# A change to a kernel

A Trainium2 kernel in raw Bass. Each change is traced through the code before it is run; then its result is given, and at the end why.

## The inputs

From the reference program:

~~~python
D_MODEL = 1024
BATCH = 1
SEQ = 256
DEPTH = 2
EPS = 1e-6
ROPE_THETA = 10000.0
MIX_WIDTH = 1024
RET_HEADS = 4
RET_HEAD_DIM = 128
RET_WIDTH = RET_HEADS * RET_HEAD_DIM
RET_CHUNK = 128
HGRN_HEADS = 4
HGRN_DK = 128
HGRN_DV = 128
HGRN_WIDTH = HGRN_HEADS * HGRN_DK
HGRN_CHUNK = 64
AB_IN = 4 * RET_WIDTH + 4 * HGRN_WIDTH
SB_HEADS = 4
SB_HEAD_DIM = 128
SB_WIDTH = SB_HEADS * SB_HEAD_DIM
DIFF_HEADS = 4
DIFF_QK_DIM = 64
DIFF_V_DIM = 128
DIFF_WIDTH = DIFF_HEADS * DIFF_V_DIM
CD_IN = 3 * SB_WIDTH + 3 * DIFF_WIDTH
Q_BLOCK = 128
N_GROUPS = 4
EXPERTS_PER_GROUP = 8
N_EXPERTS = N_GROUPS * EXPERTS_PER_GROUP
TOP_K = 2
EXPERT_FF = 512
ROW_BLOCK = 256
kernel_name = "hybrid_ret_hgrn2_stickbreak_diffattn_hiermoe"
F32 = jnp.float32
~~~

The reference program's inputs, by name, type and shape:

~~~text
x: float32 [1, 256, 1024]
positions: int32 [1, 256]
norm_mix: float32 [2, 1024]
norm_ffn: float32 [2, 1024]
w_in_ab: float32 [1, 1024, 4096]
w_out_ab: float32 [1, 1024, 1024]
ret_gnorm: float32 [1, 4, 128]
hgrn_lb_logits: float32 [3, 512]
hgrn_onorm: float32 [1, 4, 128]
w_in_cd: float32 [1, 1024, 3072]
w_out_cd: float32 [1, 1024, 1024]
diff_qnorm: float32 [1, 64]
diff_knorm: float32 [1, 64]
diff_lam_q1: float32 [1, 64]
diff_lam_k1: float32 [1, 64]
diff_lam_q2: float32 [1, 64]
diff_lam_k2: float32 [1, 64]
diff_subln: float32 [1, 128]
router_group_w: float32 [2, 1024, 4]
router_group_b: float32 [2, 4]
router_expert_w: float32 [2, 1024, 32]
router_expert_b: float32 [2, 32]
w_gate: float32 [2, 32, 1024, 512]
w_up: float32 [2, 32, 1024, 512]
w_down: float32 [2, 32, 512, 1024]
~~~

## The kernel

This version passes the check below. Parts that the changes do not touch are left out, as marked.

~~~python
from contextlib import ExitStack
import math
import numpy as np
import concourse.bass as bass
from concourse import mybir
ALU = mybir.AluOpType
ACT = mybir.ActivationFunctionType
F32 = mybir.dt.float32
I32 = mybir.dt.int32
AX = mybir.AxisListType.X
P = 128
SEQ = 256
D = 1024
LOG_EXP = "natural_log_exp_and_others"
TC = SEQ // P
KC = D // P
# ... lines 17 to 25 left out
N_EXPERTS = N_GROUPS * PER_GROUP
FF = 512
FC = FF // P
TILE = 4
SLOTS = P // TILE
QUADS = N_EXPERTS // TILE
OVER_ROUNDS = SEQ // SLOTS - 1
FIRST_CONSTS = 2 * KC + P + 96
# ... lines 34 to 44 left out
MATRICES = 3
PER_QUAD = MATRICES * TILE
QUARTERED = ((0, 0), (QUADS - 1, 2))
# ... lines 48 to 58 left out
TRI = 384
BLOCKS = ((5, 4, 0, 1, 2, 6, 3, 7), (3, 4, 0, 1, 5, 2))
OUT_ORDER = ((0, 1), (1, 0))
OUT_BANK = (4, 0)
X_BANK = (0, 4)
MIX_BANKS = ((0, 2), (6, 6))
# ... lines 65 to 67 left out
def shape_constants():
# ... lines 69 to 72 left out
    parts["gain_cols"] = np.zeros((P, 2 * KC))
# ... lines 74 to 101 left out
def build(nc, t, where, const_width, stop_after=4):
    with ExitStack() as ctx:
# ... lines 104 to 111 left out
        h = sb("h", [P, TC, KC, P])
# ... lines 113 to 116 left out
        psum = ctx.enter_context(nc.psum_tensor("psum", [P, 8, 512], F32))
        arena_w = (WIDE - 1) * UNIT
        taken = {}
        def part(who, width, shape=None, **dims):
            a = taken.get(who, 0)
            taken[who] = a + width
            assert taken[who] <= (arena_w, UNIT)[who == "last"], (who, taken)
            a += arena_w * (who == "last")
            v = wide[:, a:a + width]
            return v.rearrange(shape, **dims) if shape else v
        hT = part("last", KC * SEQ, "p (c t) -> p c t", c=KC)
        gain = part("last", D)
        def flat_pair(a):
            return a.rearrange("p a b -> p (a b)")
        def const(name):
            a, b = where[name]
            if b <= KEPT_CONSTS:
                return consts[:, a:b]
            tables, start = (masks0, KEPT_CONSTS) if b <= LAYER1_CONSTS else (masks1, LAYER1_CONSTS)
            return tables[:, a - start:b - start]
        gain_cols = const("gain_cols").rearrange("p (l c) -> p l c", l=2)
        ident, before, from_on = const("ident"), const("before"), const("from_on")
        ones = const("ones")
        sin_t, cos_t = rope[:, 0], rope[:, 1]
        qT = part("mix", 1024, "p (h t) -> p h t", h=HEADS)
        kT = part("mix", 1024, "p (h t) -> p h t", h=HEADS)
        q2T = part("mix", 1024, "p (h t) -> p h t", h=HEADS)
        k2T = part("mix", 1024, "p (h t) -> p h t", h=HEADS)
        val = part("mix", 1024, "p (c n) -> p c n", c=TC)
        val2 = part("mix", 1024, "p (c n) -> p c n", c=TC)
        st = part("mix", 2 * TRI, "p (b n) -> p b n", b=2)
        keep_mix = taken["mix"]
        cumf = part("mix", 1024, "p (h t) -> p h t", h=HEADS)
        tmp = part("mix", 1024)
        st2 = part("mix", HEADS * TRI, "p (h n) -> p h n", h=HEADS)
        by_head = lambda a: a.rearrange("p (h t) -> p h t", h=HEADS)
        h_halves = h[:, :, :, :].rearrange("p a b s -> p a (b s)")
        levels = [by_head(h_halves[:, 0, :]), by_head(h_halves[:, 1, :])]
        levels += [part("mix", 1024, "p (h t) -> p h t", h=HEADS) for _ in range(2)]
        near_q = part("last", 1024, "p (h t) -> p h t", h=HEADS)
        LAYER1_CONSTS = where["strict_add"][0]
        masks0 = part("mix", LAYER1_CONSTS - KEPT_CONSTS)
        retg = part("mix", 2 * GROUP_W, "p (a n) -> p a n", a=2)
        taken["mix1"] = keep_mix
        h_flat = h[:, :, :, :].rearrange("p a b s -> p (a b s)")
        sta = h_flat[:, 0:HEADS * TRI].rearrange("p (h n) -> p h n", h=HEADS)
        sbe = h_flat[:, HEADS * TRI:(HEADS + 1) * TRI]
        sbz = part("mix1", 2 * TRI, "p (b n) -> p b n", b=2)
        sbl = part("mix1", TRI)
        dss = part("mix1", 4 * TRI, "p (b c n) -> p b c n", b=2, c=2)
        dff = part("mix1", 2 * TRI, "p (b n) -> p b n", b=2)
        tmp1 = part("mix1", 1024)
        tmp2 = part("mix1", 1024)
        masks1 = part("mix1", const_width - LAYER1_CONSTS)
        diff_aT = part("mix1", HEADS * TRI, "p (h n) -> p h n", h=HEADS)
        sel = sb("sel", [P, TC, P])[:, :, :]
        selw = sb("selw", [P, TC, P])[:, :, :]
        spread = sb("spread", [P, TC, P])[:, :, :]
        sig = sb("sig", [P, FF])[:, :]
        y_sb = sb("y_sb", [P, D])[:, :]
        near_k = by_head(y_sb)
        rt = sb("rt", [P, 512])[:, :]
        diag = sel
        inv_row = flat_pair(selw)
        rank = sb("rank", [P, TC, N_EXPERTS + TILE])[:, :, :]
        wtab = sb("wtab", [P, TC, N_EXPERTS + TILE])[:, :, :]
        picked = sb("picked", [P, TC, N_EXPERTS])[:, :, :]
        xT = mixed[:, 0, :].rearrange("p (c s) -> p c s", c=KC)
        act_h = mixed[:, 1, 0:FF].rearrange("p (c s) -> p c s", c=FC)
        actT = mixed[:, 1, FF:2 * FF].rearrange("p (c s) -> p c s", c=FC)
        rw = sb("rw", [P, 2, KC, 36])
        rb = sb("rb", [P, 2, 36])
        gcol = sb("gcol", [P, 2, KC])
        lbt = sb("lbt", [P, 3, HEADS])
        lbw = sb("lbw", [P, 4, HEADS])
        dg = sb("dg", [P, 2, 64])
# ... lines 193 to 199 stand in the diff
                 "levels_ready", "scores_done", "st_ready", "pv_done", "sq_out", "out_used",
                 "roped", "turned", "turned_sb", "val_ready", "gate_sig", "gated", "mix_turned", "mixT_ready",
                 "out_first", "added", "finished",
                 "stick_abs", "stick_log", "stick_l", "stick_r", "stick_arg", "stick_a",
                 "diff_in", "diff_max", "diff_exp", "diff_a", "diff_turned", "diff_aT", "lam_dot", "lam_exp",
                 "logits_done", "group_max", "group_exp", "top_diff", "top_exp", "picked_ready", "ranks_done",
                 "route_ready", "norm_sq", "root_in", "root_out", "router_ready", "x_turned", "xT_first", "xT_second", "xT_third"]
        S = {n: sem(n) for n in names}
        proj_used = [sem(f"proj_used{i}") for i in range(2)]
        unit_landed = [sem(f"unit_landed{i}") for i in range(RING + WIDE)]
        over_landed = {(l, i): sem(f"over{l}_landed{i}") for l in range(2) for i in range(OVER_BUFFERS)}
        MOE_NAMES = ["sel_ready", "gathered", "xT_ready", "sig_ready", "act_ready",
                     "turned", "actT_ready", "y_ready", "spread_first", "spread_second", "round_done",
                     "turn", "used", "placed"]
        M = {l: {n: sem(f"moe{l}_{n}") for n in MOE_NAMES} for l in range(2)}
        block = ctx.enter_context(nc.Block())
        n_moe = QUADS * PER_QUAD
        in_turn = []
        for l in range(2):
            in_turn += [(l, n, p) for n, p in enumerate(PLACES_IN[l] + PLACES_OUT)]
            in_turn += [(l, UNITS_IN[l] + UNITS_OUT + u, PLACES_MOE[u % len(PLACES_MOE)]) for u in range(n_moe)]
        def unit_base(layer):
            return layer * (UNITS_IN[0] + UNITS_OUT + n_moe)
        def moe_base(layer):
            return unit_base(layer) + UNITS_IN[layer] + UNITS_OUT
        def unit_place(layer, n):
            l, m, place = in_turn[unit_base(layer) + n]
            assert (l, m) == (layer, n)
            return place
        def expert_unit(layer, u):
            return UNITS_IN[layer] + UNITS_OUT + u
        def unit_free(layer, n):
            place = unit_place(layer, n)
            return max((i + 1 for i in range(unit_base(layer) + n) if in_turn[i][2] == place), default=0)
        def unit_landings(layer, n):
            place = unit_place(layer, n)
            return 16 * sum(in_turn[i][2] == place for i in range(unit_base(layer) + n + 1))
        def last_use(layer, place):
            return max(i + 1 for i in range(unit_base(layer), moe_base(layer) + n_moe) if in_turn[i][2] == place)
        def slot(layer, n):
            place = unit_place(layer, n)
            return ring[:, place, :] if place < RING else wide[:, (place - RING) * UNIT:(place - RING + 1) * UNIT]
        def group_buffer(b):
            return ring[:, 2 * b:2 * b + 2, :].rearrange("p u (h n) -> p (u h) n", n=HALF)
        def wait_unit(eng, layer, n):
            eng.wait_ge(unit_landed[unit_place(layer, n)], unit_landings(layer, n))
        def and_wait(eng, instruction, signal, value):
            instruction.then_inc(signal, 1)
            eng.wait_ge(signal, value)
        def proj(g):
            return psum[:, 2 * (g % 2):2 * (g % 2) + 2, :]
        def wait_projected(eng, n):
            eng.wait_ge(S["unit_used"], n if n <= UNITS_IN[0] else unit_base(1) + n - UNITS_IN[0])
        def flat(a):
            return a.rearrange("p a b -> p (a b)")
        def heads(a):
            return a.rearrange("p c (h d) -> p c h d", h=HEADS)
        @block.sync
        def _(sp):
            w_in = (t["w_in_ab"], t["w_in_cd"])
            w_out = (t["w_out_ab"], t["w_out_cd"])
            def load_unit(layer, n, dst_cols, src):
                if unit_free(layer, n):
                    sp.wait_ge(S["unit_used"], unit_free(layer, n))
                sp.dma_start(dst_cols(slot(layer, n)), src).then_inc(unit_landed[unit_place(layer, n)], 16)
            def load_expert_unit(layer, u):
                quad, matrix, j = u // PER_QUAD, u // TILE % MATRICES, u % TILE
                w, rows = (("w_gate", KC), ("w_up", KC), ("w_down", FC))[matrix]
                if (quad, matrix) in QUARTERED:
                    part_ = slice(j * (rows // 4), (j + 1) * (rows // 4))
                    src = t[w][layer, quad * TILE:(quad + 1) * TILE].rearrange("e (p c) n -> p e c n", c=rows)[:, :, part_, :]
                    load_unit(layer, expert_unit(layer, u), lambda s: s.rearrange("p (e n) -> p e n", e=TILE),
                              src.rearrange("p e c n -> p e (c n)"))
                else:
                    src = t[w][layer, quad * TILE + j].rearrange("(p c) n -> p (c n)", c=rows)
                    load_unit(layer, expert_unit(layer, u), lambda s: s, src)
            def group_source(layer, quad, j):
                w, rows = (("w_gate", KC), ("w_up", KC), ("w_down", FC))[j // 2]
                part_ = slice((j % 2) * (rows // 2), (j % 2 + 1) * (rows // 2))
                src = t[w][layer, bass.ds(quad * TILE, TILE)].rearrange("e (p c) n -> p e c n", c=rows)[:, :, part_, :]
                return src.rearrange("p e c n -> p e (c n)")
            x_in = t["x"].rearrange("b (c p) d -> p (b c) d", p=P)
            sp.dma_start(x[:, 0, :], x_in[:, 0, :]).then_inc(S["x_first_landed"], 16)
            sp.dma_start(consts[:, 0:FIRST_CONSTS], t["consts"][:, 0:FIRST_CONSTS]).then_inc(S["first_landed"], 16)
            sp.dma_start(x[:, 1, :], x_in[:, 1, :]).then_inc(S["x_second_landed"], 16)
            def load_in(layer, n):
                b = BLOCKS[layer][n]
                src = w_in[layer][0].rearrange("(c p) n -> p c n", p=P)[:, :, b * 512:(b + 1) * 512]
                load_unit(layer, n, lambda s: s.rearrange("p (c n) -> p c n", c=KC), src)
            load_in(0, 0)
            with nc.allow_non_contiguous_dma("small tables"):
                sp.dma_start(pos_i[:, :], t["positions"].rearrange("b (c p) -> p (b c)", p=P)).then_inc(S["pos_landed"], 16)
                sp.dma_start(consts[:, FIRST_CONSTS:], t["consts"][:, FIRST_CONSTS:KEPT_CONSTS]).then_inc(S["consts_landed"], 16)
                sp.dma_start(lbt[:, :, :], t["hgrn_lb_logits"].rearrange("r (h p) -> p r h", p=P)).then_inc(S["lb_landed"], 16)
# ... lines 294 to 296 left out
                sp.dma_start(masks0, t["consts"][:, KEPT_CONSTS:LAYER1_CONSTS]).then_inc(S["masks0_landed"], 16)
# ... lines 298 to 314 left out
                for dst, src in small_loads:
                    sp.dma_start(dst, src).then_inc(S["small_landed"], 16)
            assert len(small_loads) == N_SMALL
            for layer in range(2):
# ... lines 319 to 321 left out
                if layer == 1:
                    sp.wait_ge(S["finished"], TC)
                    sp.dma_start(masks1, t["consts"][:, LAYER1_CONSTS:]).then_inc(S["masks_landed"], 16)
                if layer == 1:
                    sp.wait_ge(S["gain_used"], 1)
                    sp.wait_ge(S["unit_used"], last_use(0, RING + WIDE - 1))
                sp.dma_start(gain[:, :], t["norm_ffn"][layer:layer + 1, :].broadcast_to([P, D])).then_inc(S["gain_landed"], 16)
                for n in range(UNITS_OUT):
                    rows = slice(512 * OUT_ORDER[layer][n], 512 * (OUT_ORDER[layer][n] + 1))
                    src = w_out[layer][0, rows, :].rearrange("(c p) n -> p c n", p=P)
                    load_unit(layer, UNITS_IN[layer] + n, lambda s: s.rearrange("p (c n) -> p c n", c=4), src)
                mb = moe_base(layer)
                for u in range(4):
                    load_expert_unit(layer, u)
                sp.wait_ge(S["gated"], 2 * (layer + 1))
                for u in range(4, 10):
                    load_expert_unit(layer, u)
                sp.wait_ge(S["logits_done"], layer + 1)
                sp.wait_ge(S["normed"], TC * (layer + 1))
                for u in range(10, n_moe):
                    load_expert_unit(layer, u)
                sp.wait_ge(S["route_ready"], layer + 1)
                count = sp.value_load(over_i[0:1, layer:layer + 1], min_val=0, max_val=SEQ)
                with sp.If(count > SLOTS):
                    sp.wait_ge(S["unit_used"], mb + n_moe)
                    m = M[layer]
                    def over_group(n, quad, j):
                        if not (isinstance(n, int) and n == 0 and j < OVER_BUFFERS):
                            sp.wait_ge(m["used"], n * GROUPS + (j + 1 - OVER_BUFFERS))
                        sp.dma_start(group_buffer(j % OVER_BUFFERS), group_source(layer, quad, j)).then_inc(
                            over_landed[layer, j % OVER_BUFFERS], 16)
                    for j in range(GROUPS):
                        over_group(0, 0, j)
                    with sp.Fori(1, QUADS) as i:
                        for j in range(GROUPS):
                            over_group(i, i, j)
                    with sp.Fori(1, OVER_ROUNDS) as r:
                        with sp.Fori(0, QUADS) as i:
                            for j in range(GROUPS):
                                over_group(r * QUADS + i, i, j)
                    sp.wait_ge(m["used"], OVER_ROUNDS * QUADS * GROUPS)
                with sp.Else():
                    sp.nop()
            out = t["out"].rearrange("b (c p) d -> p (b c) d", p=P)
            for tc in range(TC):
                sp.wait_ge(S["finished"], TC + tc + 1)
                sp.dma_start(out[:, tc, :], x[:, tc, :]).then_inc(S["stored"], 16)
            sp.wait_ge(S["stored"], 16 * TC)
        ACC, GATE, UP, YB = 0, 4, 5, 6
        def wait_matrices(eng, layer, rnd, i, matrices):
            if isinstance(rnd, int):
                eng.wait_ge(S["unit_used"], i * PER_QUAD + (moe_base(layer) + matrices * TILE))
            else:
                eng.wait_ge(M[layer]["used"], (rnd - 1) * (QUADS * GROUPS) + i * GROUPS + 2 * matrices)
        def keep_busy(pe, times, bank, left, right):
            for _ in range(times):
                pe.matmul(psum[:, bank, 0:SEQ], left, right, start=True, stop=True, skip_group_check=True)
        def start_sums(pe, layer, banks):
            pe.wait_ge(M[layer]["y_ready"], 2)
            for b in banks:
                pe.matmul(psum[:, ACC + b, :], spread[:, 0, :], y_sb[:, 0:512], start=True, stop=False,
                          skip_group_check=True)
        def spread_back(pe, tc):
            for n in range(2):
                mm = pe.matmul(psum[:, ACC + 2 * tc + n, :], spread[:, tc, :], y_sb[:, 512 * n:512 * (n + 1)],
                               start=False, stop=False, skip_group_check=True)
            return mm
        def moe_pe(pe, layer, over, rnd):
# ... lines 390 to 402 stand in the diff
                        halfway()
                    b = (2 * matrix + j) % OVER_BUFFERS
                    pe.wait_ge(over_landed[layer, b], (((rnd - 1) * QUADS + i) * (GROUPS // OVER_BUFFERS)
                                                       + ((2 * matrix + j) // OVER_BUFFERS + 1)) * 16)
                    w = group_buffer(b).rearrange("p e (c n) -> p e c n", n=width)
                    for k in range(rows // 2):
                        c = j * (rows // 2) + k
                        for n in range(width // 512):
                            for e in range(TILE):
                                slots = slice(e * SLOTS, (e + 1) * SLOTS)
# ... lines 413 to 419 stand in the diff
                quartered = (i, matrix) in QUARTERED
                per = rows // 4
                last = (i, matrix) == (QUADS - 1, 2)
# ... lines 423 to 428 stand in the diff
                        for e in range(TILE):
                            if not quartered and c == 0 and n == 0:
                                wait_unit(pe, layer, units[e])
                            slots = slice(e * SLOTS, (e + 1) * SLOTS)
                            unit, at = (units[c // per], (e * per + c % per) * width) if quartered else (units[e], c * width)
                            mm = pe.matmul(psum[slots, out + n, :], inp[:, c, slots],
                                           slot(layer, unit)[:, at + 512 * n:at + 512 * (n + 1)],
                                           start=c == 0, stop=c == rows - 1)
                            if not quartered and c == rows - 1 and n == width // 512 - 1:
                                mm.then_inc(S["unit_used"], 1)
                    if quartered and (c + 1) % per == 0:
                        mm.then_inc(S["unit_used"], 1)
            pe.wait_ge(m["sel_ready"], n17 + 1)
            if over:
# ... lines 443 to 459 stand in the diff
                pe.wait_ge(m["act_ready"], n16 + i + 1)
                for c in range(FC):
                    pe.transpose(psum[:, GATE, c * P:(c + 1) * P], act_h[:, c, :], ident)
                for tc in range(TC):
                    mm = pe.transpose(psum[:, UP, tc * P:(tc + 1) * P], selw[:, tc, :], ident)
                mm.then_inc(m["turned"], 1)
                pe.wait_ge(m["actT_ready"], n16 + i + 1)
                pe.wait_ge(m["xT_ready"], (n17 + i) * 2 + 4)
                matrix(i, 2, YB, actT, FC, D)
            if over:
                with pe.Fori(0, QUADS) as i:
                    quad(i)
            else:
                for i in range(QUADS):
# ... lines 474 to 501 stand in the diff
                keep_gathered(i + (n17 + 2))
                act.wait_ge(m["turned"], n16 + i + 1)
                nc.scalar.copy(actT, psum[:, GATE, :].rearrange("p (c s) -> p c s", c=FC))
                nc.scalar.copy(spread, psum[:, UP, 0:TC * P].rearrange("p (c s) -> p c s", c=TC)).then_inc(m["actT_ready"], 1)
                wait_matrices(act, layer, rnd, i, 3)
                nc.scalar.copy(y_sb[:, 0:512], psum[:, YB, :]).then_inc(m["y_ready"], 1)
        def clear_outputs(layer):
            nc.vector.memset(y_sb, 0.0).then_inc(M[layer]["y_ready"], 1)
            nc.vector.memset(flat(spread), 0.0).then_inc(M[layer]["y_ready"], 1)
        def moe_dve(dve, layer, over, rnd, after_one_hots=None):
            m = M[layer]
            n17, n16 = rnd * (QUADS + 1), rnd * QUADS
            STEPS = 1
            by_slot = lambda a: a.rearrange("p c (e s) -> p c e s", e=TILE)
            each_slot = const("iota").unsqueeze(1).unsqueeze(1).broadcast_to([P, TC, TILE, SLOTS])
            def of_quad(table, quad):
                return table[:, :, bass.ds(quad * TILE, TILE)].unsqueeze(3).broadcast_to([P, TC, TILE, SLOTS])
            def placed(dst, quad):
                steps["n"] += 1
                nc.vector.tensor_tensor(by_slot(dst), each_slot, of_quad(rank, quad), ALU.is_equal).then_inc(m["placed"], 1)
                dve.wait_ge(m["placed"], steps["base"] + steps["n"])
            def one_hots(quad):
                placed(sel, quad)
                nc.vector.tensor_tensor(sel, sel, small[:, 2:4].unsqueeze(2).broadcast_to([P, TC, P]),
                                        ALU.mult).then_inc(m["sel_ready"], 1)
            def weighted(quad):
                placed(selw, quad)
                return nc.vector.tensor_tensor(by_slot(selw), by_slot(selw), of_quad(wtab, quad), ALU.mult)
            steps = {"base": n17 * 2, "n": 0}
            if after_one_hots is None:
                dve.wait_ge(m["gathered"], n17 * 2)
            one_hots(0)
            if after_one_hots is not None:
                after_one_hots(layer)
            weighted(0)
            with dve.Fori(0, QUADS) as i:
                turn = InTurn(dve, m["turn"], (n16 + i) * STEPS)
                steps.update(base=i * 2 + (n17 + 1) * 2, n=0)
                dve.wait_ge(m["gathered"], i * 2 + (n17 + 1) * 2)
                one_hots(i + 1)
                dve.wait_ge(m["sig_ready"], n16 + i + 1)
                turn(nc.vector.tensor_tensor(sig, psum[:, GATE, :], sig, ALU.mult))
                assert turn.n == STEPS
                wait_matrices(dve, layer, rnd, i, 2)
                nc.vector.tensor_tensor(act_h.rearrange("p c s -> p s c"), psum[:, UP, :].rearrange("p (s c) -> p s c", c=FC),
                                        sig.rearrange("p (s c) -> p s c", c=FC), ALU.mult).then_inc(m["act_ready"], 1)
                dve.wait_ge(m["turned"], n16 + i + 1)
                weighted(i + 1)
                wait_matrices(dve, layer, rnd, i, 3)
                nc.vector.tensor_copy(y_sb[:, 512:1024], psum[:, YB + 1, :]).then_inc(m["y_ready"], 1)
        def add_experts(dve, layer):
            for tc, signal in enumerate(("spread_first", "spread_second")):
                dve.wait_ge(M[layer][signal], 1)
                nc.vector.tensor_tensor(x[:, tc, :], x[:, tc, :], flat(psum[:, ACC + 2 * tc:ACC + 2 * tc + 2, :]),
                                        ALU.add).then_inc(S["finished"], 1)
        roots_asked, roots_taken = [], []
        def inverse_root(dve, instruction, turn, col, count):
            assert ROOTS[len(roots_asked)] == (col, count)
            roots_asked.append((col, count))
            instruction.then_inc(S["root_in"], 1)
            dve.wait_ge(S["root_out"], len(roots_asked))
            v, y, z = small[:, col:col + count], small[:, 64:64 + count], small[:, 80:80 + count]
            turn(nc.vector.tensor_tensor(z, y, y, ALU.mult))
            turn(nc.vector.tensor_tensor(z, z, v, ALU.mult))
            turn(nc.vector.tensor_scalar(z, z, -0.5, 1.5, ALU.mult, ALU.add))
            turn(nc.vector.tensor_tensor(v, y, z, ALU.mult))
# ... lines 568 to 574 left out
        def square(act, n, tc):
            if n % 2 == 1:
                act.wait_ge(S["added"], (n - 1) + tc + 1)
            elif n == 0:
                act.wait_ge(S[("x_first_landed", "x_second_landed")[tc]], 16)
# ... lines 580 to 586 left out
        def turn_x_start(pe, layer, tc):
            if layer == 0:
                pe.wait_ge(S[("x_first_landed", "x_second_landed")[tc]], 16)
            else:
                pe.wait_ge(S["finished"], tc + 1)
            for c in range(KC):
                mm = pe.transpose(psum[:, 4 + 2 * tc + c // 4, (c % 4) * P:(c % 4 + 1) * P],
                                  x[:, tc, c * P:(c + 1) * P], ident)
            mm.then_inc(S["x_start_turned"], 1)
# ... lines 596 to 600 left out
        def begin_act(act, turn, layer):
# ... lines 602 to 604 left out
            for c in range(KC // 2):
# ... lines 606 to 609 left out
        def begin_dve(dve, turn, layer):
            if layer == 0:
                dve.wait_ge(S["first_landed"], 16)
            dve.wait_ge(S["x_start_turned"], TC * layer + 1)
            gained(dve, layer, 0, 0, KC).then_inc(S["hT_first"], 1)
            dve.wait_ge(S["x_start_turned"], TC * layer + 2)
            gained(dve, layer, 1, KC // 2, KC).then_inc(S["hT_third"], 1)
# ... lines 617 to 627 left out
        def turn_x(pe, layer, tc):
            pe.wait_ge(S["added"], TC * layer + tc + 1)
            for c in range(KC):
                mm = pe.transpose(psum[:, X_BANK[layer] + 2 * tc + c // 4, (c % 4) * P:(c % 4 + 1) * P],
                                  x[:, tc, c * P:(c + 1) * P], ident)
            mm.then_inc(S["x_turned"], 1)
        def keep_xT(layer, tc, halves, copy):
            b = X_BANK[layer] + 2 * tc + halves.start
            return copy(hT[:, 4 * halves.start:4 * halves.stop, tc * P:(tc + 1) * P],
                        psum[:, b:b + halves.stop - halves.start, :].rearrange("p b (c t) -> p (b c) t", t=P))
        def turn_mixed(pe, layer, half):
            for tc in range(TC):
                for c in range(4):
                    from_c = 4 * OUT_ORDER[layer][half] + c
                    mm = pe.transpose(psum[:, MIX_BANKS[layer][half] + c // 2, (c % 2) * SEQ + tc * P:(c % 2) * SEQ + (tc + 1) * P],
                                      mixed[:, tc, from_c * P:(from_c + 1) * P], ident)
            mm.then_inc(S["mix_turned"], 1)
        def mixT(half):
            return hT[:, 4:8, :] if half else y_sb.rearrange("p (c t) -> p c t", c=4)
        def keep_mixT(layer, half, copy):
            b = MIX_BANKS[layer][half]
            return copy(mixT(half).rearrange("p (b c) t -> p b (c t)", b=2), psum[:, b:b + 2, :])
        @block.tensor
        def _(pe):
            def project(layer, n, meanwhile=None):
# ... lines 653 to 656 left out
                w = slot(layer, n).rearrange("p (c n) -> p c n", c=KC)
                banks = proj(g)
                turned = BLOCKS[layer][n] in TURNED[layer]
                for m in range(HEADS if turned else TC):
                    for c in range(KC):
                        if turned:
                            mm = pe.matmul(banks[:, m // 2, (m % 2) * SEQ:(m % 2 + 1) * SEQ],
                                           w[:, c, m * P:(m + 1) * P], hT[:, c, :], start=c == 0, stop=c == KC - 1)
                        else:
                            mm = pe.matmul(banks[:, m, :], hT[:, c, m * P:(m + 1) * P], w[:, c, :],
                                           start=c == 0, stop=c == KC - 1)
                        for step in (meanwhile or {}).get(m * KC + c + 1, ()):
                            step()
                mm.then_inc(S["unit_used"], 1)
            def wait_hT(layer, first):
                if first:
# ... lines 673 to 676 left out
            def inverse_row(layer):
                if layer == 0:
                    pe.wait_ge(S["consts_landed"], 16)
                pe.wait_ge(S["diag_ready"], layer + 1)
                pe.matmul(psum[:, 5, 0:SEQ], ones[:, 0:P], flat(diag), start=True, stop=True).then_inc(S["row_done"], 1)
            def causal(bank, q, k):
                pe.matmul(psum[:, bank, 0:SEQ], k[:, 0:P], q, start=True, stop=True)
                return pe.matmul(psum[:, bank, SEQ:TRI], k[:, P:SEQ], q[:, P:SEQ], start=True, stop=True)
            def attend(bank, hd, s, v):
                cols = slice(hd * HD, (hd + 1) * HD)
                pe.matmul(psum[:, bank, cols], s[:, 0:P], v[:, 0, cols], start=True, stop=True)
                pe.matmul(psum[:, bank + 1, cols], s[:, P:SEQ], v[:, 0, cols], start=True, stop=False)
                mm = pe.matmul(psum[:, bank + 1, cols], s[:, SEQ:TRI], v[:, 1, cols], start=False, stop=True)
                mm.then_inc(S["pv_done"], 1)
            def turn_roped(col):
                for hd in range(HEADS):
                    for tc in range(TC):
                        mm = pe.transpose(psum[:, 6 + hd // 2, (hd % 2) * SEQ + tc * P:(hd % 2) * SEQ + (tc + 1) * P],
                                          mixed[:, tc, col + hd * HD:col + (hd + 1) * HD], ident)
                mm.then_inc(S["turned"], 1)
            def turn_half(layer, half):
                pe.wait_ge(S["gated"], 2 * layer + half + 1)
                if layer == 0:
                    pe.wait_ge(proj_used[half], 4)
                elif half == 0:
# ... lines 702 to 704 left out
                turn_mixed(pe, layer, half)
            def project_out(layer, meanwhile):
                for half in range(2):
                    pe.wait_ge(S["mixT_ready"], 2 * layer + half + 1)
                    wait_unit(pe, layer, UNITS_IN[layer] + half)
                    w = slot(layer, UNITS_IN[layer] + half).rearrange("p (c n) -> p c n", c=4)
                    for tc in range(TC):
                        for c in range(4):
                            for n in range(2):
                                mm = pe.matmul(psum[:, OUT_BANK[layer] + 2 * tc + n, :], mixT(half)[:, c, tc * P:(tc + 1) * P],
                                               w[:, c, 512 * n:512 * (n + 1)], start=half == 0 and c == 0,
                                               stop=half == 1 and c == 3)
                            for step in meanwhile.get((half, tc, c), ()):
                                step()
                            if (half, tc, c) == (1, 1, 1):
                                turn_x(pe, layer, 0)
                        if half == 1 and tc == 0:
                            mm.then_inc(S["out_first"], 1)
                    mm.then_inc(S["unit_used"], 1)
            def route_and_experts(layer):
                def logits(tc):
                    for c in range(KC):
                        mm = pe.matmul(psum[:, 4, tc * 36:(tc + 1) * 36], hT[:, c, tc * P:(tc + 1) * P],
                                       rw[:, layer, c, :], start=c == 0, stop=c == KC - 1)
                    return mm
# ... lines 730 to 742 left out
                mm = pe.matmul(psum[:, 5, 32:64], ones[:, 0:P], picked[:, 0, :], start=False, stop=True, skip_group_check=True)
                mm.then_inc(S["ranks_done"], 1)
                pe.matmul(psum[:, 4, 0:32], ones[:, 0:P], picked[:, 0, :], start=True, stop=False)
                mm = pe.matmul(psum[:, 4, 0:32], ones[:, 0:P], picked[:, 1, :], start=False, stop=True)
                mm.then_inc(S["ranks_done"], 1)
                moe_pe(pe, layer, 0, 0)
            pe.wait_ge(S["filler_ready"], 1)
            keep_busy(pe, 7, 0, spread[:, 0, :], flat(spread))
            pe.wait_ge(S["first_landed"], 16)
# ... lines 752 to 763 left out
            def scores_hgrn(hd):
                pe.wait_ge(S["near_ready"], 1)
                bank = next_scores()
                def at(t):
                    return t if t < P else t + SEQ - P
                for lo in range(0, SEQ, P):
                    pe.matmul(psum[:, bank, at(lo):at(lo) + P], near_k[:, hd, lo:lo + P], near_q[:, hd, lo:lo + P],
                              start=True, stop=True, skip_group_check=True)
                pe.wait_ge(S["levels_ready"], len(LEVELS))
                for width, x_level in reversed(list(zip(LEVELS, levels))):
                    for lo in range(0, SEQ, 2 * width):
                        mid = lo + width
                        cols = at(mid) if width < P else P
                        mm = pe.matmul(psum[lo % P:lo % P + width, bank, cols:cols + width], x_level[:, hd, lo:mid],
                                       x_level[:, hd, mid:mid + width], start=True, stop=True, skip_group_check=True)
                mm.then_inc(S["scores_done"], 1)
            def scores_ret(hd):
                bank = next_scores()
                causal(bank, qT[:, hd, :], kT[:, hd, :]).then_inc(S["scores_done"], 1)
# ... lines 783 to 824 left out
            def stick_sums(hd):
# ... lines 826 to 832 left out
                mm = pe.matmul(psum[:, 5, SEQ:TRI], from_on, sbl[:, SEQ:TRI], start=True, stop=True, skip_group_check=True)
                mm.then_inc(S["stick_r"], 1)
            def diff_scores(hd):
# ... lines 836 to 839 left out
                for part_ in range(2):
                    rows = slice(64 * part_, 64 * part_ + 64)
                    pe.matmul(psum[:, 6 + part_, 0:P], q2T[rows, hd, 0:P], k2T[rows, hd, 0:P], start=True, stop=True)
                    mm = pe.matmul(psum[:, 6 + part_, P:TRI], q2T[rows, hd, P:SEQ], k2T[rows, hd, :], start=True, stop=True)
                mm.then_inc(S["scores_done"], 1)
# ... lines 845 to 888 left out
        def _(act):
# ... lines 890 to 896 left out
            def keep_turned(dst, n):
                act.wait_ge(S["turned"], n)
                nc.scalar.copy(dst.rearrange("p (b a) t -> p b (a t)", b=2), psum[:, 6:8, :]).then_inc(S["turned_sb"], 1)
            def keep_first_half(layer):
                act.wait_ge(S["mix_turned"], 2 * layer + 1)
                keep_mixT(layer, 0, nc.scalar.copy).then_inc(S["mixT_ready"], 1)
            def finish_mixer(layer):
# ... lines 904 to 906 left out
                keep_xT(layer, 0, slice(0, 2), nc.scalar.copy).then_inc(S["xT_first"], 1)
                square(act, 2 * layer + 1, 1)
                act.wait_ge(S["x_turned"], TC * layer + 2)
                keep_xT(layer, 1, slice(0, 1), nc.scalar.copy).then_inc(S["xT_second"], 1)
# ... lines 911 to 922 left out
            def keep_values(dst, g, ready):
# ... lines 924 to 926 left out
                nc.scalar.copy(small[0:1, 61:62], small[0:1, 60:61]).then_inc(proj_used[g % 2], 1)
            nc.scalar.preload_act_table_set(LOG_EXP)
            act.wait_ge(S["first_landed"], 16)
# ... lines 930 to 938 left out
            turn(nc.scalar.copy(small[0:1, 60:61], small[0:1, 0:1]))
# ... lines 940 to 975 left out
            def keep_keys():
                wait_projected(act, 12)
                nc.scalar.copy(flat(kT), flat(proj(11))).then_inc(S["turned_sb"], 1)
                act.wait_ge(S["turned_sb"], 5)
                nc.scalar.copy(small[0:1, 61:62], small[0:1, 60:61]).then_inc(proj_used[1], 1)
# ... lines 981 to 1002 left out
            def diff_keep(hd):
                act.wait_ge(S["diff_turned"], hd + 1)
                nc.scalar.copy(diff_aT[:, hd, :], psum[:, TURN_BANKS[hd], 0:TRI]).then_inc(S["diff_aT"], 1)
# ... lines 1006 to 1039 left out
        def _(pool):
            nc.gpsimd.memset(flat(spread), 0.0).then_inc(S["filler_ready"], 1)
            for layer in range(2):
                pool.wait_ge(S["gain_landed"], 16 * (layer + 1))
                for tc in range(TC):
                    pool.wait_ge(S["added"], 2 * layer + tc + 1)
                    nc.gpsimd.tensor_tensor(
                        h[:, tc].rearrange("p c q -> p q c"), x[:, tc, :].rearrange("p (q c) -> p q c", c=KC),
                        gain[:, :].rearrange("p (q c) -> p q c", c=KC), ALU.mult).then_inc(S["normed"], 1)
                pool.wait_ge(S["normed"], TC * (layer + 1))
                nc.gpsimd.memset(small[:, 62 + layer:63 + layer], 0.0).then_inc(S["gain_used"], 1)
        @block.vector
        def _(dve):
            turn = InTurn(dve, S["dve_turn"])
            V = nc.vector
            def finish_mixer(layer):
                dve.wait_ge(S["mix_turned"], 2 * layer + 2)
                keep_mixT(layer, 1, V.tensor_copy).then_inc(S["mixT_ready"], 1)
                for tc in range(TC):
                    if tc == 0:
                        dve.wait_ge(S["out_first"], layer + 1)
                    else:
                        dve.wait_ge(S["unit_used"], moe_base(layer))
# ... lines 1063 to 1072 left out
            def rope_by_head(src, dst, width, cols, t1, t2):
                half = width // 2
                n = GROUP_W // width
                x1, x2 = src[:, :, :, 0:half], src[:, :, :, half:width]
                for_all = lambda tab: tab[:, :, cols].unsqueeze(2).broadcast_to([P, TC, n, half])
# ... lines 1078 to 1080 left out
                turn(V.tensor_tensor(dst[:, :, :, 0:half], t1, t2, ALU.subtract))
                turn(V.tensor_tensor(t1, x2, c, ALU.mult))
                turn(V.tensor_tensor(t2, x1, s, ALU.mult))
                return V.tensor_tensor(dst[:, :, :, half:width], t1, t2, ALU.add)
            def inverse_rms(squares, col, count, width):
                r = small[:, col:col + count]
                turn(V.tensor_reduce(r, squares, AX, ALU.add))
                inverse_root(dve, V.tensor_scalar(r, r, 1.0 / width, EPS, ALU.mult, ALU.add), turn, col, count)
                return r
            def route(layer):
                def r3(at, n):
                    return rt[:, at:at + TC * n].rearrange("p (c n) -> p c n", c=TC)
                def over(a, n):
# ... lines 1094 to 1105 left out
                V.tensor_tensor(gl, logits[:, :, 0:4], over(gm, 4), ALU.subtract).then_inc(S["group_max"], 1)
# ... lines 1107 to 1177 left out
            dve.wait_ge(S["pos_landed"], 16)
# ... lines 1179 to 1186 left out
            dve.wait_ge(S["lb_landed"], 16)
# ... lines 1188 to 1215 left out
            dve.wait_ge(S["consts_landed"], 16)
# ... lines 1217 to 1223 left out
            def sides(a, width):
                v = flat(a).rearrange("p (i b s) -> p i b s", b=2, s=width)
                return v[:, :, 0, :], v[:, :, 1, :]
            for width, x_level in zip(LEVELS, levels):
                keys, queries = sides(cumf, width)
                key_part, query_part = sides(x_level, width)
                border = keys[:, :, width - 1].unsqueeze(2).broadcast_to([P, HEADS * SEQ // (2 * width), width])
# ... lines 1231 to 1240 left out
            for i, (width, x_level) in enumerate(zip(LEVELS, levels)):
                dve.wait_ge(S["level_exp"], i + 1)
                for dst, src in zip(sides(x_level, width), (sides(k2T, width)[0], sides(q2T, width)[1])):
# ... lines 1244 to 1260 left out
            def gated_norm(which, bank, col):
# ... lines 1262 to 1264 left out
                o = heads(psum[:, bank:bank + 2, :])
# ... lines 1266 to 1275 left out
            dve.wait_ge(S["masks0_landed"], 16)
# ... lines 1277 to 1285 left out
            dve.wait_ge(S["small_landed"], 16 * N_SMALL)
            for l in range(2):
                V.tensor_tensor(rw[:, l], rw[:, l], gcol[:, l, :].unsqueeze(2).broadcast_to([P, KC, 36]),
# ... lines 1289 to 1383 left out
            dve.wait_ge(S["masks_landed"], 16)
# ... lines 1385 to 1416 left out
def kernel(**inputs):
# ... lines 1418 to 1423 left out
    consts[:, a:b] = inputs["norm_mix"].reshape(2, KC, P).transpose(2, 0, 1).reshape(P, 2 * KC)
# ... lines 1425 to 1431 left out
~~~

## The check

Each version is built for the chip and then run in the instruction-level simulator with its race detector on. The run must end, and the outputs must be finite and agree with the reference within bounds. A version can fail by a data race, a semaphore race, a deadlock, NaN or inf, wrong values, a read of memory that it has not written, or a refusal by the build. The simulator fills memory that was never written with NaN and refuses most reads of bytes that still belong to an earlier tile.

## Change 1, to the kernel above

~~~diff
--- before.py
+++ after.py
@@ -193,7 +193,7 @@
         dlam = sb("dlam", [P, 4, 64])
         subln = sb("subln", [P, HD])
         over_i = sb("over_i", [P, 2], I32)
-        names = ["small_landed", "x_first_landed", "x_second_landed", "first_landed", "pos_landed", "lb_landed", "masks0_landed", "masks_landed", "consts_landed", "filler_ready", "gain_landed", "gain_used", "unit_used", "stored",
+        names = ["small_landed", "gather_begun", "xT_begun", "x_first_landed", "x_second_landed", "first_landed", "pos_landed", "lb_landed", "masks0_landed", "masks_landed", "consts_landed", "filler_ready", "gain_landed", "gain_used", "unit_used", "stored",
                  "act_turn", "dve_turn", "rope_args", "rope_ready", "pos_ready",
                  "squares", "normed", "x_start_turned", "hT_first", "hT_second", "hT_third", "diag_ready", "row_done", "f_scaled", "q_scaled", "lb_in", "lb_exp",
                  "f_sig", "f_ready", "f_log", "cum_ready", "q_sig", "mid_in", "mid_exp", "level_in", "level_exp", "near_ready",
@@ -390,13 +390,18 @@
             m = M[layer]
             n17, n16 = rnd * (QUADS + 1), rnd * QUADS
             mb = moe_base(layer)
+            def gather_chunks(a, b, bank=None):
+                for c in range(a, b):
+                    for tc in range(TC):
+                        mm = pe.matmul(psum[:, YB + c // 4 if bank is None else bank, (c % 4) * P:(c % 4 + 1) * P], h[:, tc, c, :],
+                                       sel[:, tc, :], start=tc == 0, stop=tc == TC - 1)
+                return mm
             def gather(chunks=KC // 2):
                 for half in range(2):
-                    for c in range(4 * half, 4 * half + chunks):
-                        for tc in range(TC):
-                            mm = pe.matmul(psum[:, YB + half, (c % 4) * P:(c % 4 + 1) * P], h[:, tc, c, :],
-                                           sel[:, tc, :], start=tc == 0, stop=tc == TC - 1)
-                    mm.then_inc(m["gathered"], 1)
+                    gather_chunks(4 * half, 4 * half + chunks).then_inc(m["gathered"], 1)
+            def gather_rest():
+                gather_chunks(4, 8).then_inc(m["gathered"], 1)
+                pe.wait_ge(m["xT_ready"], 1)
             def over_matrix(i, matrix, out, inp, rows, width, halfway):
                 for j in range(2):
                     if j == 1:
@@ -413,7 +418,7 @@
                                 mm = pe.matmul(psum[slots, out + n, :], inp[:, c, slots], w[:, e, k, 512 * n:512 * (n + 1)],
                                                start=c == 0, stop=c == rows - 1)
                     mm.then_inc(m["used"], 1)
-            def matrix(i, matrix, out, inp, rows, width, halfway=lambda: None, only_last=False):
+            def matrix(i, matrix, out, inp, rows, width, halfway=lambda: None, only_last=False, quarterway=lambda: None):
                 if over:
                     return over_matrix(i, matrix, out, inp, rows, width, halfway)
                 units = [expert_unit(layer, i * PER_QUAD + matrix * TILE + j) for j in range(TILE)]
@@ -423,6 +428,8 @@
                 for c in range(rows - per if last else 0, rows) if only_last else range(rows - per if last else rows):
                     if c == rows // 2:
                         halfway()
+                    if c == rows // 4:
+                        quarterway()
                     if quartered and c % per == 0:
                         wait_unit(pe, layer, units[c // per])
                     for n in range(width // 512):
@@ -443,17 +450,28 @@
                 pe.wait_ge(m["y_ready"], 2 * (n16 + 1))
             else:
                 pe.wait_ge(S["normed"], TC * (layer + 1))
-            gather()
             count = None
-            if not over:
+            if over:
+                gather()
+            else:
+                gather_chunks(0, 2, YB + 1).then_inc(S["gather_begun"], 1)
+                gather_chunks(2, 4).then_inc(m["gathered"], 1)
                 pe.wait_ge(S["route_ready"], layer + 1)
                 count = pe.value_load(over_i[0:1, layer:layer + 1], min_val=0, max_val=SEQ)
             def quad(i, last=False):
-                pe.wait_ge(m["xT_ready"], (n17 + i) * 2 + 1)
-                matrix(i, 0, GATE, xT, KC, FF, halfway=lambda: pe.wait_ge(m["xT_ready"], (n17 + i) * 2 + 2))
+                first = not over and i == 0
+                if first:
+                    pe.wait_ge(S["xT_begun"], layer + 1)
+                else:
+                    pe.wait_ge(m["xT_ready"], (n17 + i) * 2 + 1)
+                matrix(i, 0, GATE, xT, KC, FF, halfway=lambda: pe.wait_ge(m["xT_ready"], (n17 + i) * 2 + 2),
+                       quarterway=gather_rest if first else lambda: None)
                 pe.wait_ge(m["y_ready"], 2 * (n16 + i + 1))
                 for tc in range(TC):
                     spread_back(pe, tc)
+                if not last:
+                    up_and_down(i)
+            def up_and_down(i, last=False):
                 matrix(i, 1, UP, xT, KC, FF)
                 pe.wait_ge(m["sel_ready"], n17 + i + 2)
                 gather(1 if last else KC // 2)
@@ -474,28 +492,34 @@
                     quad(i, last=i == QUADS - 1)
             if over:
                 return
-            def last_quarter():
+            def last_quad():
+                up_and_down(QUADS - 1, last=True)
                 keep_busy(pe, 3, UP, ident, ones)
                 matrix(QUADS - 1, 2, YB, actT, FC, D, only_last=True)
             with pe.If(count > SLOTS):
-                last_quarter()
+                last_quad()
                 with pe.Fori(0, OVER_ROUNDS) as r:
                     moe_pe(pe, layer, 1, r + 1)
                 pe.wait_ge(m["y_ready"], 2 * (QUADS * (OVER_ROUNDS + 1) + 1))
             with pe.Else():
-                last_quarter()
+                last_quad()
                 pe.wait_ge(m["y_ready"], 2 * (QUADS + 1))
             for tc, signal in enumerate(("spread_first", "spread_second")):
                 spread_back(pe, tc).then_inc(m[signal], 1)
         def moe_act(act, layer, over, rnd):
             m = M[layer]
             n17, n16 = rnd * (QUADS + 1), rnd * QUADS
-            def keep_gathered(gathers):
-                for half in range(2):
+            def keep_gathered(gathers, first=False):
+                if first:
+                    act.wait_ge(S["gather_begun"], layer + 1)
+                    nc.scalar.copy(xT[:, 0:2, :], psum[:, YB + 1, 0:2 * P].rearrange("p (c s) -> p c s", s=P)).then_inc(S["xT_begun"], 1)
+                    act.wait_ge(m["gathered"], 1)
+                    nc.scalar.copy(xT[:, 2:4, :], psum[:, YB, 2 * P:4 * P].rearrange("p (c s) -> p c s", s=P)).then_inc(m["xT_ready"], 1)
+                for half in range(1 if first else 0, 2):
                     act.wait_ge(m["gathered"], gathers * 2 + (half - 1))
                     nc.scalar.copy(xT[:, 4 * half:4 * half + 4, :],
                                    psum[:, YB + half, :].rearrange("p (c s) -> p c s", s=P)).then_inc(m["xT_ready"], 1)
-            keep_gathered(n17 + 1)
+            keep_gathered(n17 + 1, first=not over)
             with act.Fori(0, QUADS) as i:
                 wait_matrices(act, layer, rnd, i, 1)
                 nc.scalar.activation(sig, psum[:, GATE, :], ACT.Sigmoid).then_inc(m["sig_ready"], 1)
~~~

### Trace

1. Hunks in order.
 - Names: semaphores `gather_begun` and `xT_begun` are added to `S`.
 - `moe_pe` helpers: `gather` is rebuilt on `gather_chunks(a, b, bank)`. `gather_rest` is new: chunks 4..7, an increment of `gathered`, and a wait on `xT_ready`.
 - `matrix`: a `quarterway` argument, called at `c == rows // 4`.
 - Start of `moe_pe`: the over path keeps `gather()`. The normal path sends chunks 0,1 to bank YB+1 = 7 and chunks 2,3 to bank 6, then reads `count`.
 - `quad`: a special first trip. The up and down part moves to `up_and_down`, skipped when `last`.
 - Tail: `last_quad` runs `up_and_down(QUADS - 1, last=True)` inside both branches.
 - `moe_act`: `keep_gathered` has a `first` form with three copies into `xT`.

2. Index arithmetic of the first gather. `YB + c // 4 if bank is None else bank` parses as `(YB + c // 4)` or `bank`. Chunks 0,1 write bank 7, columns 0:256. Chunks 2,3 write bank 6, columns 256:512. Chunks 4..7 later write bank 7, columns 0:512. ScalarE reads bank 7 `0:2 * P` into `xT[:, 0:2]`, bank 6 `2 * P:4 * P` into `xT[:, 2:4]`, and all of bank 7 into `xT[:, 4:8]`. Shapes are [128,2,128], [128,2,128], [128,4,128]. Each copy reads only columns written for its chunks. Bank 6 columns 0:256 stay unwritten by this gather, and no first-trip copy reads them.

3. Can chunks 4..7 overwrite bank 7 before chunks 0,1 are copied out, or collide with that read? `gather_rest` runs at c = 2 of quad 0, matrix 0. Quad 0 began with `pe.wait_ge(S["xT_begun"], layer + 1)`, and `xT_begun` rides on the copy reading bank 7. That read is complete. ScalarE may then be reading bank 6 while TensorE writes bank 7. The Trainium skill's PSUM page puts the conflict at bank and quadrant, so different banks are clear.

4. Are bits of an open sum cleared? During `gather_rest` the GATE sums in bank 4 are open after c = 0,1. A `first_mm` clears only the bank it writes, by the same page. The gather writes bank 7. Within bank 7 each chunk finishes tc = 0,1 before the next chunk starts, so a later clear finds no unfinished sum.

5. First matrix by hand, layer 0, rows = 8, per = 2. c = 0,1 read `xT[:, 0:2]`, covered by `xT_begun` 1. At c = 2, `gather_rest` raises `gathered` to 2 and waits `xT_ready >= 1`, which is the copy of chunks 2,3. At c = 4, `halfway` waits `(0 + 0) * 2 + 2` = 2, the copy of chunks 4..7. The expert weights are still awaited by `wait_unit(pe, layer, units[c // per])` at c = 0,2,4,6. `mm` in `gather_chunks` is local, so the `unit_used` increment stays on the expert matmul.

6. ScalarE side. It waits `gather_begun` 1, then `gathered` 1, then in the loop from half 1 `gathered >= 1 * 2 + 0` = 2. Its `xT_ready` increments number 2, as before. Trip i = 0 of the Fori calls `keep_gathered(2)`: waits 3 and 4, giving `xT_ready` 3 and 4. TensorE's quad 0 needs 4 before `matrix(i, 2, ...)`, and quad 1 waits 3 and 4. Middle trip i = 3: waits 9 and 10, and quad 4 waits 9 and 10. Last trip i = 7: waits 17 and 18, and `gather(1)` supplies both. All agree.

7. Do ScalarE and TensorE wait on each other? ScalarE needs `gathered` 1, issued before `value_load`. TensorE at c = 2 issues chunks 4..7 before waiting `xT_ready` 1. That wait needs only `gathered` 1, and the one for 2 needs only `gathered` 2. No cycle.

8. `gathered` 2 now comes after `route_ready`, where formerly it came before. Does anything needed for `route_ready` wait for `gathered` 2? VectorE's printed order is `one_hots(0)`, `after_one_hots(layer)`, `weighted(0)`, then the loop's wait `i*2 + (n17+1)*2` = 2. The body of `after_one_hots` is left out. The printed waits on `gathered` lie after it. The sync queue loads all expert units before it waits `route_ready`, and does not produce it. No printed line makes a cycle.

9. `sel` is read later now. VectorE writes `sel` again in `one_hots(i + 1)` after `gathered >= 2`, carried by the last matmul of `gather_rest`; the TensorE page says matmuls complete in program order, so every `sel` read is finished. `h` was written by GpSimd under `normed`, awaited before the first gather. The aliases in `h` used by layer 1's mixer come after later gathers of the same `h`.

10. Early write of `xT[:, 0:2]`, in `mixed[:, 0]`. The latest TensorE readers before it are the transposes of `turn_mixed`. They precede the matmul carrying `gather_begun` in program order, so they completed first. The later writes to `xT[:, 4:8]` run beside TensorE reads of `xT[:, 2:4]`, which are disjoint columns.

11. Semaphore ownership. `gather_begun` is raised once per layer by TensorE, `xT_begun` once per layer by ScalarE; thresholds are `layer + 1`. `gathered` and `xT_ready` keep one raising engine each per layer. Layer 1 uses its own `m`, so the literal 1 in `gather_rest` and in `keep_gathered` is right there. The over path has `first` false on both engines. The printed names and lists come to roughly 140 with the rings.

12. The moved tail. Quads 0..6 call `up_and_down(i)` directly. Quad 7 runs gate and `spread_back`, then each branch runs up, `gather(1)`, the transposes, c = 0..2 of down, `keep_busy`, and c = 3. The runtime order is the old one, each branch is complete, and exactly one runs. `sel_ready` wait is 9, supplied by VectorE's `one_hots(0)` plus eight trips. In the over loop `quad(i)` has `last=False`, so it still calls `up_and_down(i)`. `first = not over and i == 0` short-circuits, so no register value is compared.

13. `quarterway` elsewhere: the default does nothing. For matrix 2, rows // 4 = 1 triggers only the default.

14. Old bank 6/7 readers in layer 1 (the transposed `x`) were already ordered before the old `gather`; the new start retains the `sel_ready` and `normed` waits and shifts bank 7 ahead by only four chunks on the same queue. The logits read `hT`, including the parts copied out of banks 6 and 7, and feed the routing that produces `sel`; `sel_ready` therefore follows those copies.

15. Weighing. No fault was found. The riskiest access is the reuse of bank 7 by chunks 4..7, closed by `pe.wait_ge(S["xT_begun"], layer + 1)`. The remaining doubt is the unprinted body of `after_one_hots`. The forecast is that the version passes.

Verdict before the run: it passes the check (chance of passing: 90 in 100).

### Result

The version passed the check. It also gave the right result on a Trainium2 chip.

## Why change 1 passed

A near version failed with a data race:

~~~text
PsumBankConflict: PSUM bank conflict (core 0): Activation READ(psum) and the earlier PE WRITE(psum) both use PSUM bank 6, partitions 0-31, and nothing orders them: the earlier instruction is PE instruction #405 and engine Activation is only synchronized with PE instructions through #401.
Prior Instruction I-1220 :  PE Matmult out=[dt.float32@psum_set+3456:[[4096, 128], [1, 128]]] in=[dt.float32@sel_set+128:[[256, 128], [1, 128]], dt.float32@h_set+1408:[[2048, 128], [1, 128]]] start_tensor_calc=False stop_tensor_calc=True tile_size=(128, 128) tile_position=(0, 0)  update:S[moe0_gathered]++1
[cut]
~~~

From that version to this one:

~~~diff
--- before.py
+++ after.py
@@ -391,8 +391,8 @@
             n17, n16 = rnd * (QUADS + 1), rnd * QUADS
             mb = moe_base(layer)
-            def gather_chunks(a, b):
+            def gather_chunks(a, b, bank=None):
                 for c in range(a, b):
                     for tc in range(TC):
-                        mm = pe.matmul(psum[:, YB + c // 4, (c % 4) * P:(c % 4 + 1) * P], h[:, tc, c, :],
+                        mm = pe.matmul(psum[:, YB + c // 4 if bank is None else bank, (c % 4) * P:(c % 4 + 1) * P], h[:, tc, c, :],
                                        sel[:, tc, :], start=tc == 0, stop=tc == TC - 1)
                 return mm
@@ -455,5 +455,5 @@
                 gather()
             else:
-                gather_chunks(0, 2).then_inc(S["gather_begun"], 1)
+                gather_chunks(0, 2, YB + 1).then_inc(S["gather_begun"], 1)
                 gather_chunks(2, 4).then_inc(m["gathered"], 1)
                 pe.wait_ge(S["route_ready"], layer + 1)
@@ -513,5 +513,5 @@
                 if first:
                     act.wait_ge(S["gather_begun"], layer + 1)
-                    nc.scalar.copy(xT[:, 0:2, :], psum[:, YB, 0:2 * P].rearrange("p (c s) -> p c s", s=P)).then_inc(S["xT_begun"], 1)
+                    nc.scalar.copy(xT[:, 0:2, :], psum[:, YB + 1, 0:2 * P].rearrange("p (c s) -> p c s", s=P)).then_inc(S["xT_begun"], 1)
                     act.wait_ge(m["gathered"], 1)
                     nc.scalar.copy(xT[:, 2:4, :], psum[:, YB, 2 * P:4 * P].rearrange("p (c s) -> p c s", s=P)).then_inc(m["xT_ready"], 1)
~~~

The tightest place is the start of the first gather. After `gather_chunks(0, 2, YB + 1).then_inc(S["gather_begun"], 1)` TensorE goes straight on to chunks 2 and 3, while ScalarE, released by `gather_begun`, copies chunks 0 and 1. No semaphore holds either back. The argument `YB + 1` keeps this legal: the copy reads bank 7 while the matmuls write bank 6.

In the near version both sat in bank 6. The message's write is at `psum_set+3456` = 6 × 512 + 384, and `h_set+1408` is tc 1, chunk 3: the matmul carrying `moe0_gathered`. ScalarE was synchronized only through #401, and #405 is four matmuls later, the last of chunks 2 and 3. The reading copy is the one that signals `xT_begun`: #401 carries `gather_begun`, and ScalarE's next wait, on `gathered` 1, would have synchronized it through #405. Its columns 0:256 did not overlap the written ones, but the bank did. The Trainium skill's PSUM page gives the deciding rule: two engines on one bank and quadrant collide even at disjoint columns, so order must be kept by bank.

Bank 7 is then reused by chunks 4 to 7. `pe.wait_ge(S["xT_begun"], layer + 1)` comes before them. Bank 6 is read by ScalarE only after `gathered` 1, and `pe.wait_ge(m["xT_ready"], 1)` covers its next use.

The trace in hindsight. The forecast was right. Step 3 came nearest to the deciding reason: it applied the bank-and-quadrant rule and closed the reuse of bank 7 with `xT_begun`. It tested only the later overlap, ScalarE on bank 6 with TensorE on bank 7. The first one, the copy of chunks 0 and 1 from bank 7 beside chunks 2 and 3 going to bank 6, was never closed as a pair; step 2 only recorded its banks. Step 15 ranked the reuse as riskiest, whereas the near version failed on the first overlap.

Step 8 rested on the left-out body of `after_one_hots`, and step 14 on left-out routing lines; the passing run settles the doubt about a deadlock there.

To carry over. When a PSUM gather is split so that another engine starts copying its first part early, check which bank the producer writes next without waiting: disjoint columns of the same bank and quadrant still conflict, so the part being copied needs its own bank or an ordering wait.
